# A change to a kernel

A Trainium2 kernel in raw Bass. Each change is traced through the code before it is run; then its result is given, and at the end why.

## The inputs

From the reference program:

~~~python
D_MODEL = 1024
BATCH = 1
SEQ = 2048
DEPTH = 2
N_META = 16
BLOCK = 128
ROPE_THETA = 10000.0
NORM_EPS = 1e-6
NEG_INF = -1e30
A_HEADS = 16
A_KV_HEADS = 2
A_HEAD_DIM = D_MODEL // A_HEADS
A_GROUP = A_HEADS // A_KV_HEADS
A_WINDOW = 128
A_Q_W = A_HEADS * A_HEAD_DIM
A_KV_W = A_KV_HEADS * A_HEAD_DIM
A_QKV = A_Q_W + 2 * A_KV_W
B_HEADS = 16
B_NOPE = 64
B_ROPE = 32
B_V = 64
B_Q_RANK = D_MODEL // 4
B_KV_RANK = D_MODEL // 8
B_IN = B_Q_RANK + B_KV_RANK + B_ROPE
N_GROUPS = 4
EXPERTS_PER_GROUP = 8
N_EXPERTS = N_GROUPS * EXPERTS_PER_GROUP
TOP_K = 2
D_EXPERT = D_MODEL // 4
MOE_BLOCK = 128
N_A_LAYERS = (DEPTH + 1) // 2
N_B_LAYERS = DEPTH // 2
kernel_name = "hybrid_swa_sink_mla_hier_moe_meta"
_drawn_inputs = setup_inputs
def setup_inputs(seed: int = 0) -> dict:
    key = jax.random.key(seed)
    ks = iter(jax.random.split(key, 32))
    f32 = jnp.float32
    def nrm(shape):
        return jax.random.normal(next(ks), shape, f32)
    def dense(shape, fan_in):
        return nrm(shape) * (fan_in ** -0.5)
    def gain(shape):
        return 1.0 + 0.02 * nrm(shape)
    return {
        "x": nrm((BATCH, SEQ, D_MODEL)),
        "meta_tokens": nrm((N_META, D_MODEL)),
        "attn_norm": gain((DEPTH, D_MODEL)),
        "ffn_norm": gain((DEPTH, D_MODEL)),
        "final_norm": gain((D_MODEL,)),
        "a_w_qkv": dense((N_A_LAYERS, D_MODEL, A_QKV), D_MODEL),
        "a_b_qkv": 0.02 * nrm((N_A_LAYERS, A_QKV)),
        "a_sinks": 0.5 * nrm((N_A_LAYERS, A_HEADS)),
        "a_w_o": dense((N_A_LAYERS, A_Q_W, D_MODEL), A_Q_W),
        "a_b_o": 0.02 * nrm((N_A_LAYERS, D_MODEL)),
        "b_w_in": dense((N_B_LAYERS, D_MODEL, B_IN), D_MODEL),
        "b_q_norm": gain((N_B_LAYERS, B_Q_RANK)),
        "b_kv_norm": gain((N_B_LAYERS, B_KV_RANK)),
        "b_w_uq": dense((N_B_LAYERS, B_Q_RANK, B_HEADS * (B_NOPE + B_ROPE)), B_Q_RANK),
        "b_w_ukv": dense((N_B_LAYERS, B_KV_RANK, B_HEADS * (B_NOPE + B_V)), B_KV_RANK),
        "b_w_o": dense((N_B_LAYERS, B_HEADS * B_V, D_MODEL), B_HEADS * B_V),
        "moe_w_group": dense((DEPTH, D_MODEL, N_GROUPS), D_MODEL),
        "moe_b_group": 0.01 * nrm((DEPTH, N_GROUPS)),
        "moe_w_router": dense((DEPTH, D_MODEL, N_EXPERTS), D_MODEL),
        "moe_b_router": 0.01 * nrm((DEPTH, N_EXPERTS)),
        "moe_w_gate": dense((DEPTH, N_EXPERTS, D_MODEL, D_EXPERT), D_MODEL),
        "moe_w_up": dense((DEPTH, N_EXPERTS, D_MODEL, D_EXPERT), D_MODEL),
        "moe_w_down": dense((DEPTH, N_EXPERTS, D_EXPERT, D_MODEL), D_EXPERT),
    }
def setup_inputs(seed=0):
    import zlib
    import numpy as np
    out = dict(_drawn_inputs(seed))
    spreads = {}
    factors = {'final_norm': 2.877,
     'a_sinks': 6.854,
     'b_q_norm': 5.696,
     'b_kv_norm': 6.176,
     'moe_b_group': 3.599}
    for name, (base, spread) in spreads.items():
        noise = np.random.default_rng([zlib.crc32(name.encode()), seed]).standard_normal(out[name].shape)
        drawn = base * np.exp(spread * noise) if base else spread * noise
        out[name] = __import__('jax').numpy.asarray(drawn.astype(out[name].dtype))
    for name, factor in factors.items():
        out[name] = (out[name] * factor).astype(out[name].dtype)
    return out
~~~

## The kernel

This version passes the check below. Parts that the changes do not touch are left out, as marked.

~~~python
import math
from contextlib import ExitStack
import concourse.bass as bass
import numpy as np
from concourse import mybir
F32 = mybir.dt.float32
F32R = mybir.dt.float32r
BF16 = mybir.dt.bfloat16
I32 = mybir.dt.int32
U32 = mybir.dt.uint32
ALU = mybir.AluOpType
ACT = mybir.ActivationFunctionType
# ... lines 13 to 17 left out
META = 16
NT = 1 + SEQ // P
# ... lines 20 to 22 left out
HEADS, HD = 16, 64
QW, KVW = HEADS * HD, 2 * HD
# ... lines 25 to 32 left out
GROUPS, PER, EXPERTS = 4, 8, 32
# ... lines 34 to 66 left out
def over_steps(eng, first, last, loop_from, loop_to, body, unroll=2):
    for c in range(first, loop_from):
# ... lines 69 to 75 left out
class Space:
    def __init__(self, nc, ctx, tag):
        self.nc, self.ctx, self.tag, self.taken = nc, ctx, tag, []
        ctx.callback(self.release)
    def release(self):
        self.nc.clear_and_free_semaphores(self.taken)
# ... lines 82 to 86 left out
    def sem(self, name):
        self.taken.append(self.nc.alloc_semaphore(f"{self.tag}_{name}"))
        return self.taken[-1]
# ... lines 90 to 99 left out
def attention_a(nc, io, dram):
    with ExitStack() as ctx:
# ... lines 102 to 149 left out
        consts, early = s.sem("consts"), s.sem("early")
# ... lines 151 to 186 left out
        with nc.Block() as block:
            @block.sync
            def _(sp):
                sp.dma_start(ident[:, :], io["ident"]).then_inc(early, 16)
                sp.dma_start(gcol[:, :], io["gain_a"]).then_inc(early, 16)
# ... lines 192 to 220 left out
                for k in range(4):
                    for g in range(2):
                        at = META * (2 * k + g)
                        sp.dma_start(vmeta[at:at + META, k, HD * g:HD * g + HD], v[0:META, 0, HD * g:HD * g + HD]).then_inc(vm_ready, 16)
# ... lines 225 to 280 left out
            def _(act):
# ... lines 282 to 309 left out
                def job(p, k):
# ... lines 311 to 317 left out
                act.wait_ge(early, 32)
# ... lines 319 to 324 left out
                for k in range(PAIRS):
                    job(-1, k)
                    if k == 5:
                        square(2)
                for q in range(NP + 3):
# ... lines 330 to 336 left out
                    job(n, k)
# ... lines 338 to 363 left out
            def _(dve):
# ... lines 365 to 380 left out
                def job(p, k):
# ... lines 382 to 404 left out
                dve.wait_ge(early, 32)
# ... lines 406 to 416 left out
                for k in range(2, 8, 2):
                    job(-2, k)
                for k in range(PAIRS):
                    job(-1, k)
                for q in range(NP + 4):
# ... lines 422 to 438 left out
                    job(n, k)
# ... lines 440 to 455 left out
            def _(pe):
                pe.wait_ge(early, 32)
# ... lines 458 to 500 left out
                def job(p, k):
# ... lines 502 to 517 left out
                for p in (-2, -1):
                    for k in range(PAIRS):
                        job(p, k)
                for q in range(NP + 4):
# ... lines 522 to 535 left out
                    job(n, k)
# ... lines 537 to 574 left out
def project_and_route(nc, io, dram, keep, layer):
    with ExitStack() as ctx:
        s = Space(nc, ctx, f"pr{layer}")
        first = layer == 0
# ... lines 579 to 619 left out
        both = s.sb("both", [P, 2, EXPERTS], BF16)
# ... lines 621 to 632 left out
        NCONST = 9 if first else 8
        w_in = s.sems("w_in", 4)
        w_high, w_split = s.sem("w_high"), s.sem("w_split")
        NCLEAR = 4 if first else 1
# ... lines 637 to 663 left out
        with nc.Block() as block:
            @block.sync
            def _(sp):
                sp.dma_start(o[:, 0, :], dram["oT"][0:P, :]).then_inc(o_in[0], 16)
                for c in range(DC):
                    if c >= 4:
                        sp.wait_ge(w_split, c - 3)
                    if first:
                        for g in range(2):
                            at = QW // 2 * g + HD * c
                            sp.dma_start(wo[HD * g:HD * g + HD, c % 4, :], io["a_w_o"][0, at:at + HD, :]).then_inc(w_in[c % 4], 16)
# ... lines 675 to 687 left out
                if first:
# ... lines 689 to 694 left out
                def load(i):
# ... lines 696 to 701 left out
                    if not first:
# ... lines 703 to 723 left out
            def _(pool):
# ... lines 725 to 739 left out
                def step(i):
                    if i.turn is None and i.c == 0 and first:
# ... lines 742 to 748 left out
                    if i.back(-1).live() and first:
# ... lines 750 to 761 left out
            def _(act):
# ... lines 763 to 771 left out
                for c in range(DC):
                    act.wait_ge(w_in[c % 4], 16 * (2 if first else 1) * (c // 4 + 1))
# ... lines 774 to 797 left out
            def _(dve):
# ... lines 799 to 812 left out
                def route(j):
# ... lines 814 to 848 left out
                    nc.vector.tensor_tensor(both[:, j.slot, :], hot[:, j.slot, 0, :], hot[:, j.slot, 1, :], ALU.add).then_inc(chosen, 1)
# ... lines 850 to 873 left out
                def step(i):
# ... lines 875 to 885 left out
                    if i.live():
                        for b in range(2):
                            dve.wait_ge(projected, i.count(2, 1 + b))
                            if b == 0:
                                if first:
# ... lines 891 to 909 left out
            def _(pe):
# ... lines 911 to 930 left out
                def step(i):
# ... lines 932 to 945 left out
                    if k.live():
# ... lines 947 to 949 left out
                        nc.tensor.matmul(RK[:, 0:EXPERTS], tri[:, 0:P], both[:, k.slot, :], start=True, stop=True)
                        nc.tensor.matmul(RK[:, EXPERTS:2 * EXPERTS], tri[:, P:2 * P], both[:, k.slot, :], start=True, stop=True).then_inc(ranked, 1)
# ... lines 952 to 984 left out
        U = s.ps("U", [P, 2, 512])
# ... lines 986 to 1205 left out
def combine_and_project_b(nc, io, dram, keep):
    with ExitStack() as ctx:
# ... lines 1208 to 1270 left out
        with nc.Block() as block:
# ... lines 1272 to 1475 left out
            def _(pe):
                pe.wait_ge(consts, 16 * NCONST)
                def step(i):
# ... lines 1479 to 1490 left out
                        for cc in range(DC):
                            last = nc.tensor.matmul(B[:, 2, 0:B_IN], xT[:, cc, :], win[:, cc, :], start=(cc == 0), stop=(cc == DC - 1))
                        last.then_inc(latent, 1)
                    j = i.back(1)
                    if j.live():
                        pe.wait_ge(cn_ready, j.count(1, 1))
                        pe.wait_ge(kpe_ready, j.count(1, 1))
                        if j.after(2):
                            pe.wait_ge(qT_act, j.back(2).count(2, 1))
                        for cc in range(3):
                            nc.tensor.transpose(B[:, 3, P * cc:P * cc + P], cn[:, j.slot, P * cc:P * cc + P], ident[:, :])
                        nc.tensor.transpose(B[0:ROPE, 3, 3 * P:4 * P], kpe[:, j.slot, :], ident[:, :]).then_inc(cflipped, 1)
                        pe.wait_ge(cT_ready, j.count(1, 1))
                        for b in range(2):
                            if j.after(2):
                                pe.wait_ge(qT_act if b else qT_dve, j.back(2).count(2, 2 if b else 1))
                            for cc in range(4):
                                at = P * (4 * b + cc)
                                last = nc.tensor.matmul(B[:, 4 + b, P * cc:P * cc + P], wuk[:, at:at + P], cT[:, 2, :], start=True, stop=True)
                            last.then_inc(kp, 1)
                        for b in range(2):
                            if j.after(2):
                                if b == 0:
                                    pe.wait_ge(qT_dve, j.back(2).count(2, 2))
                                else:
                                    pe.wait_ge(v_dve, j.back(1).count(1, 1))
                            elif j.after(1) and b == 1:
                                pe.wait_ge(v_dve, 1)
                            last = nc.tensor.matmul(B[:, 6 + b, :], cT[:, 2, :], wuv[:, 512 * b:512 * b + 512], start=True, stop=True)
                            last.then_inc(vp, 1)
                        for b in range(3):
                            if b == 0:
                                pe.wait_ge(x_act, i.count(1, 1) if i.live() else NT)
                            if b == 1:
                                pe.wait_ge(x_dve, i.count(1, 1) if i.live() else NT)
                            if b == 2:
                                pe.wait_ge(c_ready, i.count(1, 1) if i.live() else NT)
                            for cc in range(2):
                                last = nc.tensor.matmul(B[:, b, :], cT[:, cc, :], wuq[:, cc, 512 * b:512 * b + 512], start=(cc == 0), stop=(cc == 1))
                            last.then_inc(qp, 1)
                    k = i.back(2)
                    if k.live():
                        pe.wait_ge(roped, k.count(1, 1))
                        for a in range(4):
                            if j.live():
                                pe.wait_ge((cT_ready, k_act, k_dve, v_act)[a], j.count(1, 1))
                            else:
                                pe.wait_ge((qT_act, qT_dve)[a % 2], k.count(2, -1 + a // 2))
                            for hh in range(4):
                                n = 4 * a + hh
                                last = nc.tensor.transpose(B[0:QD, 3 + a, P * hh:P * hh + P], q[:, k.slot, QD * n:QD * n + QD], ident[:, :])
                            last.then_inc(qflipped, 1)
                over_steps(pe, 0, 2 + NT, 4, NT - 1, step, unroll=4)
def attention_b(nc, io, dram):
    PAIRS = HEADS // 2
    CK = 4
    NG = (NT - 1) // 4
    RING = 4
    def tiles_of(g):
        return range(4 * g + 1, 4 * g + 5)
    def chunks_of(t):
        pieces = [(0, META)] + [(META + P * (b - 1), P) for b in range(1, t + 1)]
        return [(pieces[c][0], sum(n for _, n in pieces[c:c + CK])) for c in range(0, t + 1, CK)]
    units = []
    for p in range(PAIRS):
        for g in range(NG):
            units += [(p, g, b) for b in [*range(1, 4 * g + 5), 0]]
        units.append((p, NG, 0))
    NU = len(units)
    PU = NU // PAIRS
    opens = {(p, g): U for U, (p, g, b) in reversed(list(enumerate(units)))}
    closes = {(p, g): U for U, (p, g, b) in enumerate(units)}
    def on_dve(U):
        p, g, b = units[U]
        return 0 < g < NG and b > 0 and (U - opens[p, g]) % 5 in (1, 3)
    scans = []
    for p in range(PAIRS):
        for g in range(NG):
            for t in ([0] if g == 0 else []) + list(tiles_of(g)):
                scans += [(p, g, h, t, c) for c in range(len(chunks_of(t))) for h in range(2)]
    work = {U: [] for U in range(-1, NU + 8)}
    taken = 0
    for U in range(-1, NU):
        while taken < len(scans) and taken < (12 if U < 0 else min(2 * U + 44, 4 * U + 18)):
            scan = scans[taken]
            work[U].append(("scan", *scan))
            taken += 1
            if taken == len(scans) or scans[taken][:2] != scan[:2]:
                p, g = scan[:2]
                at = work[U] if U < 0 else work[U + 1]
                at.append(("reduce", p, g))
                if g == 0:
                    at.append(("shift", p, NG, 0))
                at += [("shift", p, g, h) for h in range(2)]
                assert U < 0 or U + 1 < opens[p, g]
    for (p, g), U in closes.items():
        work[U + 2 if g == NG else U + 4].append(("early" if g == NG else "divide", p, g))
    jobs = [(U, job) for U in range(-1, NU + 8) for job in work[U] if job[0] != "reduce"]
    index = {job: j for j, (U, job) in enumerate(jobs)}
    shifts = [job for U, job in jobs if job[0] == "shift"]
    shift_count = {job[1:]: k + 1 for k, job in enumerate(shifts)}
    def pv_count(U):
        return sum(1 for _, g, _ in units[:U + 1] if g < NG)
    pv_counts = [pv_count(U) for U in range(NU)]
    dve_adds = [sum(1 for V in range(U + 1) if on_dve(V)) for U in range(NU)]
    pool_adds = [sum(1 for V in range(U + 1) if units[V][1] < NG and not on_dve(V)) for U in range(NU)]
    with ExitStack() as ctx:
        s = Space(nc, ctx, "ab")
        ident = s.sb("ident", [P, P])
        identb = s.sb("identb", [P, P], BF16)
        mask = s.sb("mask", [P, P], BF16)
        maskT = s.sb("maskT", [P, P], BF16)
        ones = s.sb("ones", [P, HD])
        q_hi, q_lo = s.sb("q_hi", [QD + 1, 2, 2, ROWS], F32R), s.sb("q_lo", [QD, 2, 2, ROWS], F32R)
        k_hi, k_lo = s.sb("k_hi", [QD + 1, 2, 2, KEYS], F32R), s.sb("k_lo", [QD, 2, 2, KEYS], F32R)
        v = s.sb("v", [P, 2, 2, NT, HD])
        pT = s.sb("pT", [P, RING, 2, 512])
        acc = s.sb("acc", [P, 2, 2, 512])
        acc2 = s.sb("acc2", [P, 2, 2, 512])
        mx = s.sb("mx", [P, 2, NT, NG + 1])
        m = s.sb("m", [P, 2, NT])
        den = s.sb("den", [P, 512])
        o = s.sb("o", [P, 2, 512])
        o0 = s.sb("o0", [P, P])
        S = s.ps("S", [P, 2, 2, 512])
        O = s.ps("O", [P, 2, 512])
        W = s.ps("W", [P, 2, 512])
        consts = s.sem("consts")
        cleared = s.sem("cleared")
        raw_in = s.sems("raw_in", 2)
        v_in = s.sems("v_in", 2)
        high, low = s.sem("high"), s.sem("low")
        filled, emptied = s.sem("filled"), s.sem("emptied")
        m_ready = s.sem("m_ready")
        shifted = s.sem("shifted")
        scored = s.sem("scored")
        exped = s.sem("exped")
        summed = s.sem("summed")
        added_dve, added_pool = s.sem("added_dve"), s.sem("added_pool")
        merged = s.sem("merged")
        o_ready = s.sem("o_ready")
        o_out = s.sems("o_out", 2)
        o0_ready = s.sem("o0_ready")
        o0_out = s.sem("o0_out")
        def first_tile(U):
            p, g, b = units[U]
            return 0 if g == NG else max(4 * g + 1, b)
        def width(U):
            p, g, b = units[U]
            return P if g == NG else P * (4 * g + 5 - first_tile(U))
        def depth(U):
            return P if units[U][2] > 0 else META
        def raw_count(p):
            return 16 * (6 + 4 * (p // 2))
        def split_piece(p, i):
            g, kind, h = i // 4, i // 2 % 2, i % 2
            if kind == 0:
                cols = slice(P * (4 * g + 1) if g else 0, P * (4 * g + 5))
                return q_hi[0:QD, p % 2, h, cols], q_lo[0:QD, p % 2, h, cols]
            cols = slice(META + 512 * g if g else 0, META + 512 * (g + 1))
            r = QD if p < 2 else HD
            return k_hi[0:r, p % 2, h, cols], k_lo[0:r, p % 2, h, cols]
        with nc.Block() as block:
            @block.sync
            def _(sp):
                def load(p):
                    b = p % 2
                    if p >= 2:
                        sp.wait_ge(scored, PU * (p - 1))
                    for h in range(2):
                        sp.dma_start(k_lo[0:HD, b, h, :].bitcast(F32), dram["kT"][2 * p + h]).then_inc(raw_in[b], 16)
                        if p < 2:
                            sp.dma_start(k_lo[HD:QD, b, h, :].bitcast(F32), dram["kpeT"]).then_inc(raw_in[b], 16)
                        sp.dma_start(q_lo[:, b, h, :].bitcast(F32), dram["qT"][2 * p + h]).then_inc(raw_in[b], 16)
                    if p >= 2:
                        sp.wait_ge(summed, pv_counts[PU * (p - 1) - 1])
                        sp.wait_ge(filled, index["early", p - 2, NG] + 1)
                    for h in range(2):
# ... lines 1669 to 1676 left out
                for U in range(-1, NU + 8):
                    if U >= PU and U % PU == 0 and U // PU + 1 < PAIRS:
                        load(U // PU + 1)
                    for kind, p, *at in work[U]:
                        if kind == "divide":
                            g = at[0]
                            sp.wait_ge(o_ready, NG * p + g + 1)
                            sp.dma_start(oT[:, 4 * g + 1:4 * g + 5, P * p:P * p + P],
                                         o[:, g % 2, :].rearrange("r (n t) -> r n t", t=P)).then_inc(o_out[g % 2], 16)
                        if kind == "early":
                            sp.wait_ge(o0_ready, p + 1)
                            sp.dma_start(oT[:, 0, P * p:P * p + P], o0[:, :]).then_inc(o0_out, 16)
                for b in range(2):
                    sp.wait_ge(o_out[b], 16 * PAIRS * NG // 2)
                sp.wait_ge(o0_out, 16 * PAIRS)
            @block.gpsimd
            def _(pool):
# ... lines 1694 to 1705 left out
                def add(U):
                    p, g, b = units[U]
                    G, n, r = (NG * p + g) % 2, width(U), depth(U)
                    pool.wait_ge(exped, U + 1)
                    to = acc[0:r, G, :, 512 - n:512]
                    if U == opens[p, g]:
                        if NG * p + g >= 2:
                            before = (p, g - 2) if g >= 2 else (p - 1, g + 2)
                            pool.wait_ge(filled, index[("divide", *before)] + 1)
# ... lines 1715 to 1727 left out
                for U in range(NU):
                    p, u = divmod(U, PU)
                    if units[U][1] < NG and not on_dve(U):
                        add(U)
                    if p == 0 and u in (0, 1, 2, 3, 5, 6, 7, 8, 14, 15, 16, 17):
                        lower(0, 4 + (0, 1, 2, 3, 5, 6, 7, 8, 14, 15, 16, 17).index(u))
# ... lines 1734 to 1736 left out
            def _(act):
# ... lines 1738 to 1743 left out
                for U in range(NU):
# ... lines 1745 to 1747 left out
                    if U >= RING:
                        V = U - RING
                        if units[V][1] == NG:
                            act.wait_ge(filled, index["early", units[V][0], NG] + 1)
# ... lines 1752 to 1762 left out
            def _(dve):
                dve.wait_ge(cleared, 1)
                def scan(j, p, g, h, t, c):
                    n = chunks_of(t)[c][1]
                    dve.wait_ge(filled, j + 1)
                    nc.vector.reduce_max(mx[:, h, t, c:c + 1], W[:, j % 2, 0:n], AX.X).then_inc(emptied, 1)
# ... lines 1769 to 1774 left out
                def shift(j, p, g, h):
                    dve.wait_ge(filled, j + 1)
                    if g == NG:
                        for k in range(2):
                            last = nc.vector.tensor_scalar(q_hi[QD:QD + 1, p % 2, k, 0:P], W[QD:QD + 1, j % 2, P * k:P * k + P], -1.0, None, ALU.mult)
                            if k == 0:
                                last.then_inc(shifted, 1)
                    else:
                        last = nc.vector.tensor_scalar(q_hi[QD:QD + 1, p % 2, h, P * (4 * g + 1):P * (4 * g + 5)], W[QD:QD + 1, j % 2, :], -1.0, None,
                                                       ALU.mult)
                        last.then_inc(shifted, 1)
                    dve.drain().then_inc(emptied, 1)
                def divide(j, p, g):
                    G = NG * p + g
                    dve.wait_ge(filled, j + 1)
                    dve.wait_ge(summed, pv_counts[closes[p, g]])
                    if G >= 2:
                        dve.wait_ge(o_out[g % 2], 16 * (G // 2))
                    nc.vector.reciprocal(den[:, :], W[:, j % 2, :]).then_inc(emptied, 1)
                    dve.drain()
                    nc.vector.tensor_tensor(o[:, g % 2, :], O[:, g % 2, :], den[:, :], ALU.mult).then_inc(o_ready, 1)
                def early(j, p):
                    dve.wait_ge(filled, j + 1)
                    if p >= 1:
                        dve.wait_ge(o0_out, 16 * p)
                    nc.vector.reciprocal(den[:, 0:P], W[:, j % 2, P:2 * P])
                    dve.drain()
                    nc.vector.tensor_tensor(o0[:, :], W[:, j % 2, 0:P], den[:, 0:P], ALU.mult).then_inc(o0_ready, 1)
                    dve.drain().then_inc(emptied, 1)
                def add(U):
                    p, g, b = units[U]
                    G, n = (NG * p + g) % 2, width(U)
                    dve.wait_ge(exped, U + 1)
                    to = acc2[:, G, :, 512 - n:512]
                    if U == opens[p, g] + 1:
                        if NG * p + g >= 2:
                            dve.wait_ge(merged, NG * p + g - 1)
# ... lines 1812 to 1815 left out
                for U in range(-1, NU + 8):
                    for job in work[U]:
                        kind, *at = job
                        if kind == "scan":
                            scan(index[job], *at)
                        if kind == "reduce":
                            reduce(*at)
                        if kind == "shift":
                            shift(index[job], *at)
                        if kind == "divide":
                            divide(index[job], *at)
                        if kind == "early":
                            early(index[job], at[0])
                    if 1 <= U <= NU and on_dve(U - 1):
                        add(U - 1)
            @block.tensor
            def _(pe):
                pe.wait_ge(consts, 16 * 4)
                pe.wait_ge(cleared, 1)
                def score(U):
                    p, g, b = units[U]
                    n, at = width(U), P * first_tile(U)
                    kb = slice(META + P * (b - 1), META + P * b) if b else slice(0, P)
                    if U == opens[p, g]:
                        pe.wait_ge(low, 16 * p + 4 * (g % NG + 1))
                        pe.wait_ge(shifted, shift_count[p, g, 0 if g == NG else 1])
                    if U >= 2:
                        pe.wait_ge(exped, U - 1)
                    diagonal = g == NG or b >= 4 * g + 1
                    for h in range(2):
                        to, qs = S[:, U % 2, h, 0:n], slice(at, at + n)
                        nc.tensor.matmul(to, k_hi[:, p % 2, h, kb], q_hi[:, p % 2, h, qs], start=True, stop=False)
                        nc.tensor.matmul(to, k_hi[0:QD, p % 2, h, kb], q_lo[:, p % 2, h, qs], start=False, stop=False)
                        last = nc.tensor.matmul(to, k_lo[:, p % 2, h, kb], q_hi[0:QD, p % 2, h, qs], start=False, stop=not diagonal)
                        if diagonal:
                            last = nc.tensor.matmul(S[:, U % 2, h, 0:P], identb[:, :], maskT[:, :], start=False, stop=True)
                    last.then_inc(scored, 1)
                def room(j):
                    if j >= 2:
                        pe.wait_ge(emptied, j - 1)
                def scan(j, p, g, h, t, c):
                    lo, n = chunks_of(t)[c]
                    pe.wait_ge(high, 16 * p + 4 * (g + 1))
                    room(j)
                    diagonal = c == len(chunks_of(t)) - 1
                    last = nc.tensor.matmul(W[:, j % 2, 0:n], q_hi[0:QD, p % 2, h, P * t:P * t + P], k_hi[0:QD, p % 2, h, lo:lo + n],
                                            start=True, stop=not diagonal)
                    if diagonal:
                        d = min(P, n)
                        last = nc.tensor.matmul(W[:, j % 2, n - d:n], identb[:, :], mask[:, 0:d], start=False, stop=True)
                    last.then_inc(filled, 1)
                def shift(j, p, g, h):
                    pe.wait_ge(m_ready, NG * p + g % NG + 1)
                    room(j)
                    for k in range(2 if g == NG else 4):
                        one = m[:, k, 0:1] if g == NG else m[:, h, 4 * g + 1 + k:4 * g + 2 + k]
                        last = nc.tensor.transpose(W[:, j % 2, P * k:P * k + P], one.to_broadcast([P, P]), ident[:, :])
                    last.then_inc(filled, 1)
                def divide(j, p, g):
                    G = NG * p + g
                    pe.wait_ge(merged, G + 1)
                    room(j)
                    for h in range(2):
                        last = nc.tensor.matmul(W[HD * h:HD * h + HD, j % 2, :], ones[:, :], acc[:, G % 2, h, :], start=True, stop=True)
                    last.then_inc(filled, 1)
                def early(j, p):
                    U = closes[p, NG]
                    pe.wait_ge(exped, U + 1)
                    pe.wait_ge(v_in[p % 2], 32 * (p // 2 + 1))
                    room(j)
                    for h in range(2):
                        weights = pT[0:META, U % RING, h, 0:P]
                        nc.tensor.matmul(W[HD * h:HD * h + HD, j % 2, 0:P], v[0:META, p % 2, h, 0, :], weights, start=True, stop=True)
                        last = nc.tensor.matmul(W[HD * h:HD * h + HD, j % 2, P:2 * P], ones[0:META, :], weights, start=True, stop=True)
                    last.then_inc(filled, 1)
                def attend(U):
                    p, g, b = units[U]
                    n, r, G = width(U), depth(U), NG * p + g
                    pe.wait_ge(exped, U + 1)
                    if U == opens[p, g]:
                        pe.wait_ge(v_in[p % 2], 32 * (p // 2 + 1))
                        if G >= 2:
                            pe.wait_ge(o_ready, G - 1)
                    for h in range(2):
# ... lines 1900 to 1920 stand in the diff
        return nc.values_load(counts[0:1, at], min_val=0, max_val=2 * KEYS)
    with nc.If(count(slice(EXPERTS, EXPERTS + 1)) > 0):
        with nc.Fori(0, EXPERTS) as e:
            n = count(bass.ds(e, 1))
            with nc.If(n > CAP):
                with nc.Fori(0, OVER) as b:
                    with nc.If(n > b * P + CAP):
                        expert_block(nc, io, dram, layer, e, e * STRIDE + b * P + CAP)
def expert_block(nc, io, dram, layer, e, start):
    with ExitStack() as ctx:
        s = Space(nc, ctx, f"eb{layer}")
        ident = s.sb("ident", [P, P])
        wg = s.sb("wg", [P, DC, FE])
        wu = s.sb("wu", [P, DC, FE])
        wd = s.sb("wd", [P, FC, D])
        slot = s.sb("slot", [P, 2], I32)
        x = s.sb("x", [P, D])
        xT = s.sb("xT", [P, DC, P])
        act_g = s.sb("act_g", [P, FC, P])
        hT = s.sb("hT", [P, FC, P])
        y = s.sb("y", [P, D])
        T = s.ps("T", [P, 2, 512])
        G = s.ps("G", [P, 512])
        U = s.ps("U", [P, 512])
        Y = s.ps("Y", [P, 2, 512])
        ident_in, slot_in, gu_in, d_in, x_in = (s.sem(n) for n in ("ident_in", "slot_in", "gu_in", "d_in", "x_in"))
        flipped, copied, gated, silued, h_ready, downed, y_ready, y_out = (
            s.sem(n) for n in ("flipped", "copied", "gated", "silued", "h_ready", "downed", "y_ready", "y_out"))
        def of_expert(t):
            return t[bass.ds(e, 1)].rearrange("a p n -> (a p) n")
        with nc.Block() as block:
            @block.sync
            def _(sp):
                sp.dma_start(slot[:, :], dram["slot"][bass.ds(start, P), :]).then_inc(slot_in, 16)
                sp.dma_start(ident[:, :], io["ident"]).then_inc(ident_in, 16)
                for w, name in ((wg, "moe_w_gate"), (wu, "moe_w_up")):
                    sp.dma_start(w[:, :, :].rearrange("p c f -> p (c f)"),
                                 of_expert(io[name][layer].rearrange("e (p c) f -> e p (c f)", c=DC))).then_inc(gu_in, 16)
                sp.dma_start(wd[:, :, :].rearrange("p c f -> p (c f)"),
                             of_expert(io["moe_w_down"][layer].rearrange("e (p c) f -> e p (c f)", c=FC))).then_inc(d_in, 16)
            @block.gpsimd
            def _(pool):
                pool.wait_ge(slot_in, 16)
                pool.indirect_dma_start(x[:, :], None, dram["xn"], bass.IndirectOffsetOnAxis(ap=slot[:, 0:1], axis=0)).then_inc(x_in, 16)
                pool.wait_ge(y_ready, 2)
                pool.indirect_dma_start(dram["y"], bass.IndirectOffsetOnAxis(ap=slot[:, 1:2], axis=0), y[:, :], None,
                                        bounds_check=2 * ROWS - 1, oob_is_err=False).then_inc(y_out, 16)
                pool.wait_ge(y_out, 16)
            @block.scalar
            def _(act):
                for b in range(2):
                    act.wait_ge(flipped, b + 1)
                    nc.scalar.copy(xT[:, 4 * b:4 * b + 4, :].rearrange("p c t -> p (c t)"), T[:, b, :]).then_inc(copied, 1)
                act.wait_ge(gated, 1)
                nc.scalar.activation(act_g[:, :, :].rearrange("p c t -> p (c t)"), G[:, 0:FC * P], ACT.Silu).then_inc(silued, 1)
                act.wait_ge(downed, 1)
                nc.scalar.copy(y[:, 0:512], Y[:, 0, :]).then_inc(y_ready, 1)
            @block.vector
            def _(dve):
                dve.wait_ge(silued, 1)
                nc.vector.tensor_tensor(hT[:, :, :].rearrange("p c t -> p (c t)"), act_g[:, :, :].rearrange("p c t -> p (c t)"),
                                        U[:, 0:FC * P], ALU.mult).then_inc(h_ready, 1)
                dve.wait_ge(downed, 2)
                nc.vector.tensor_copy(y[:, 512:D], Y[:, 1, :]).then_inc(y_ready, 1)
            @block.tensor
            def _(pe):
                pe.wait_ge(ident_in, 16)
                pe.wait_ge(x_in, 16)
                for b in range(2):
                    for c in range(4 * b, 4 * b + 4):
                        last = nc.tensor.transpose(T[:, b, P * (c % 4):P * (c % 4) + P],
                                                   x[:, :].rearrange("p (q c) -> p c q", c=DC)[:, c, :], ident[:, :])
                    last.then_inc(flipped, 1)
                pe.wait_ge(gu_in, 32)
                pe.wait_ge(copied, 2)
                for w, out in ((wg, G), (wu, U)):
                    for k in range(FC):
                        for c in range(DC):
                            last = nc.tensor.matmul(out[:, P * k:P * k + P], w[:, c, :].rearrange("p (q k) -> p k q", k=FC)[:, k, :], xT[:, c, :],
                                                    start=(c == 0), stop=(c == DC - 1))
# ... lines 2001 to 2092 left out
def program(nc, io, out):
    dram = {}
    def scratch(name, shape, dt=F32):
        dram[name] = nc.dram_tensor(f"scratch_{name}", shape, dt, kind="Internal").ap()
# ... lines 2097 to 2157 left out
def kernel(**inputs):
# ... lines 2159 to 2166 left out
    io = {k[3:]: nc.dram_tensor(k, a.shape, mybir.dt.from_np(a.dtype), kind="ExternalInput").ap() for k, a in arrays.items()}
    out = nc.dram_tensor("out", (1, SEQ, D), F32, kind="ExternalOutput").ap()
# ... lines 2169 to 2171 left out
~~~

## The check

Each version is built for the chip and then run in the instruction-level simulator with its race detector on. The run must end, and the outputs must be finite and agree with the reference within bounds. A version can fail by a data race, a semaphore race, a deadlock, NaN or inf, wrong values, a read of memory that it has not written, or a refusal by the build. The simulator fills memory that was never written with NaN and refuses most reads of bytes that still belong to an earlier tile. The race detector takes semaphore waits and drains, with what follows from them, as order. Queue order serves between TensorE's matmuls and transposes, except in the row-tile case below; on another engine it does not order a compute instruction's write after an earlier compute instruction's read, whatever the distance. It also counts as data races, when nothing orders them, two engines on one PSUM bank and 32-partition quadrant, reads included; two matmuls from different row tiles of one tiling mode into one bank and quadrant; and two Pool instructions in which different Q7 cores both read or both write the same 16 partitions, the cores being counted from each operand's start partition. A wait on an engine's compute instruction covers its earlier compute instructions. Most reads of SBUF or PSUM bytes last written under another tensor's name are refused, padding included.

## Change 1, to the kernel above

~~~diff
--- before.py
+++ after.py
@@ -1900,21 +1900,25 @@
                         last = nc.tensor.matmul(O[HD * h:HD * h + HD, G % 2, 512 - n:512], v[0:r, p % 2, h, b, :], pT[0:r, U % RING, h, 0:n],
                                                 start=(U == opens[p, g]), stop=(U == closes[p, g]), skip_group_check=True)
                     last.then_inc(summed, 1)
-                for U in range(-1, NU + 8):
-                    if 0 <= U < NU:
-                        score(U)
-                    for job in work[U]:
-                        kind, *at = job
-                        if kind == "scan":
-                            scan(index[job], *at)
-                        if kind == "shift":
-                            shift(index[job], *at)
-                        if kind == "divide":
-                            divide(index[job], *at)
-                        if kind == "early":
-                            early(index[job], at[0])
-                    if 0 <= U - 2 < NU and units[U - 2][1] < NG:
-                        attend(U - 2)
+                for first in range(-2, NU + 8, 2):
+                    both = (first, first + 1)
+                    for U in both:
+                        if 0 <= U < NU:
+                            score(U)
+                    for U in both:
+                        for job in work.get(U, []):
+                            kind, *at = job
+                            if kind == "scan":
+                                scan(index[job], *at)
+                            if kind == "shift":
+                                shift(index[job], *at)
+                            if kind == "divide":
+                                divide(index[job], *at)
+                            if kind == "early":
+                                early(index[job], at[0])
+                    for U in both:
+                        if 0 <= U - 2 < NU and units[U - 2][1] < NG:
+                            attend(U - 2)
 def experts_beyond(nc, io, dram, keep, layer):
     counts = keep["counts"]
     def count(at):
~~~

### Trace

1. The diff has one hunk, in the `pe` program of `attention_b`.
   - The loop `for U in range(-1, NU + 8)` becomes `for first in range(-2, NU + 8, 2)` with `both = (first, first + 1)`.
   - Both `score` calls come first (PSUM `S`; waits on `low`, `shifted`, `exped`; increments `scored`).
   - The jobs of both units follow (PSUM `W`; increments `filled`; waits on `high`, `emptied`, `m_ready`, `merged`, `exped`, `v_in`). `work.get(U, [])` replaces `work[U]`.
   - Both `attend` calls come last (PSUM `O`; increments `summed`).
   - No buffer, shape or operand changes, and the ACT, DVE, Pool and SP programs keep their order.

2. Range and coverage. `PAIRS` is 8. With `NT` = 17, `NG` is 4. Units per p are 5 + 9 + 13 + 17 + 1 = 45, so `PU` = 45 and `NU` = 360. The old loop ran U from -1 to 367. The new pairs run (-2,-1), (0,1), …, (366,367). Only U = -2 is new; `work` has no such key, so `get` returns an empty list, and neither `score` nor `attend` fires there. Every unit and job is still issued exactly once.

3. Job order. Could `index[job]` stop matching the order in which PE increments `filled`? Jobs are numbered by ascending U, and within a pair the first unit's jobs come before the second's. The counts behind `filled` and `room(j)` keep their sequence, and so do the two banks `W[:, j % 2]`. The numbering holds.

4. The `S` slots. Does scoring two units ahead overwrite a bank that ACT still reads? `score(U)` keeps `if U >= 2: pe.wait_ge(exped, U - 1)`. In pair (2,3), `score(2)` waits for 1 and `score(3)` for 2. Those are the exps of units 0 and 1, which are the previous holders of `S[:, 0]` and `S[:, 1]`. The reuse is guarded.

5. The `exped` wait against ACT's ring. Could ACT be waiting for an `attend` that now sits behind the second `score`? `score(first + 1)` needs the exp of unit first - 1. ACT's guard for that unit concerns V = first - 5 (`V = U - RING`, `RING` = 4). For the printed early branch, that unit's early job is in `work[V + 2]` = `work[first - 3]`, in the preceding pair. `attend(first - 5)` runs at U = first - 3, also in the preceding pair. ACT's other branch is left out, but an attend of V would already be issued. No cycle arises here.

6. The wait at a group's opening. `score(U)` also has
   `if U == opens[p, g]:` … `pe.wait_ge(shifted, shift_count[p, g, 0 if g == NG else 1])`.
   `shifted` is incremented by DVE's `shift`, which begins with `dve.wait_ge(filled, j + 1)`, and that increment comes from PE's own `shift` job. The PE shift job must therefore be issued before the opening score. The old loop relied on `assert U < 0 or U + 1 < opens[p, g]`: a shift in `work[U + 1]` falls at least one trip before the opening. With pairs, the question is whether a shift sits at opens - 1 while opens is odd, since both then share a pair and the score goes first.

7. Scan counts for p = 0. `chunks_of(t)` gives ceil((t + 1) / 4) chunks.
   - g = 0 has tiles 0 to 4 with 1, 1, 1, 1, 2 chunks: 6, times two heads is 12 scans.
   - g = 1 has tiles 5 to 8 with 2, 2, 2, 3 chunks: 9, times two is 18, so 30 in total.
   - `opens[0, 0]` = 0 and `opens[0, 1]` = 5.

8. Placement for p = 0. At U = -1 the limit is 12, so g = 0 finishes and its reduce and shifts go to `work[-1]`: (0, 4, 0), (0, 0, 0), (0, 0, 1), with counts 1, 2, 3. Pair (-2,-1) runs them before `score(0)`, so the first opening is safe. For U >= 0 the limit is min(2U + 44, 4U + 18): 18 at U = 0, 22 at 1, 26 at 2, 30 at 3. At U = 3, `taken` reaches 30, the next scan belongs to (0, 2), and `at = work[U + 1]` is `work[4]`. The shifts (0, 1, 0) and (0, 1, 1) land there with counts 4 and 5. The assertion holds, since 4 < 5, so the build-time schedule raises nothing.

9. The trip first = 4, `both` = (4, 5). PE issues `score(4)`, then `score(5)`. Unit 5 is `opens[0, 1]`, and its wait is `shifted` >= 5. Only three shifts have been issued by PE, all from `work[-1]`, so `shifted` can be at most 3. The jobs of `work[4]`, which hold the fourth and fifth shift, stand after this wait on the same PE program. DVE cannot produce the missing increments: its `shift` for (0, 1, 0) waits for a `filled` value that PE has not reached.

10. Can another increment satisfy it? In DVE's `shift`, either branch adds one to `shifted` per shift job (for `g == NG` only at `k == 0`). The printed PE, SP and ACT lines do not touch `shifted`, and m_ready or reduce cannot replace it. The preceding `low` wait on 8 does not matter: if met, PE blocks at the next line; if not, it blocks there.

11. What stops around it. ACT can exp unit 4 at most and then lacks `scored` for unit 5. DVE waits for `filled`, and Pool soon waits for `exped`. Trips first = 0 and first = 2 hold no opening beyond unit 0, so PE does get this far.

12. Weighing. The reordered accesses checked in `S` and `W` keep their waits, so no race or uninitialised read is found before the stop. The self-wait of PE at `score(5)` on a shift behind it is reached on every schedule. The forecast is a deadlock in the first layer-B attention, at unit 5.

Verdict before the run: it deadlocks (chance of passing: 2 in 100).

### Result

The version deadlocked.

~~~text
DeadlockException: Deadlock detected!
simulate(): machine quiescent with 7 timeline(s) still parked — deadlock:
  Core 0: DVE waits for PE, PE waits for DVE.
  The program has branches, so an instruction said to be still to come may never run.
  Core 0: DVE is stuck at I-16858 (TensorScalarPtr, kernel.py:1783): ab_filled (Sem109) is 33 and must be >= 34. PE I-19303 (Matmult, kernel.py:1872) would add 1, but comes 11 instructions after I-19291, where PE is stuck; 798 more instructions would add to it.
  Core 0: PE is stuck at I-19291 (EventSemaphore, just before kernel.py:1847): ab_shifted (Sem112) is 3 and must be >= 5. DVE I-16858 (TensorScalarPtr, kernel.py:1783) would add 1, but DVE is stuck at it; 68 more instructions would add to it.
  Core 0: SP is stuck at I-13735 (DMACopy, kernel.py:1684): ab_o_ready (Sem119) is 0 and must be >= 1. DVE I-16909 (TensorTensor, kernel.py:1795) would add 1, but comes 28 instructions after I-16858, where DVE is stuck; 31 more instructions would add to it.
  Core 0: PL is stuck at I-13922 (TensorCopy, kernel.py:1715): ab_exped (Sem114) is 5 and must be >= 6. ACT I-15148 (Activation, kernel.py:1758) would add 1, but comes 1 instruction after I-15147, where ACT is stuck; 354 more instructions would add to it.
  Core 0: ACT is stuck at I-15147 (EventSemaphore, just before kernel.py:1758): ab_scored (Sem113) is 5 and must be >= 6. PE I-19297 (Matmult, kernel.py:1849) would add 1, but comes 6 instructions after I-19291, where PE is stuck; 354 more instructions would add to it.
~~~

## Trying a fix

Step 9 found it: PE is stuck before line 1847 with `ab_shifted` 3 of 5, while DVE at line 1783 lacks `ab_filled` 34 (33 reached), owed by PE's later shift. A repair must issue `work[4]` before `score(5)`; splitting such pairs does so without renumbering jobs.

~~~diff
--- before.py
+++ after.py
@@ -1901,6 +1901,9 @@
                                                 start=(U == opens[p, g]), stop=(U == closes[p, g]), skip_group_check=True)
                     last.then_inc(summed, 1)
+                trips = []
                 for first in range(-2, NU + 8, 2):
-                    both = (first, first + 1)
+                    apart = first + 1 in opens.values() and any(job[0] == "shift" for job in work.get(first, []))
+                    trips += [(first,), (first + 1,)] if apart else [(first, first + 1)]
+                for both in trips:
                     for U in both:
                         if 0 <= U < NU:
~~~

Trip (4, 5) becomes two trips in the old order, so both shifts precede `score(5)`. By the scan limits, later groups place their shifts at least three units before their openings, so every other pair stays joined. Exps needed by second scores depend on attends, adds and jobs of earlier trips. Job numbering and totals stay. The remaining risk is a left-out `low` or merge wait that ties an odd opening to jobs behind it; this seems unlikely. Chance of passing: 90 in 100.

The patched version passed the check.

The pass confirms that one split, the pair (4, 5), ends the deadlock; the patched version was not run on a chip. It cures the fault and gives up joint scoring of units 4 and 5 alone; the other 184 pairs stay. The cause's "must issue `work[4]` before `score(5)`" is too strong: its two shifts suffice. The forecast's exp argument rests partly on a guess at ACT's left-out lines. No other printed place needs mending.

## Why change 1 failed

The code sets the rule: DVE adds to `shifted` only after PE's own `shift` job has raised `filled`, so that job must precede the group's opening score in PE's program. Before the change, unit 4's jobs preceded `score(5)`; the assertion's margin held for single trips. A chip would hang too, since the waits are circular; the Trainium skill's page "Debugging Trainium Hangs" lists unsatisfiable waits as a cause.

The trace in hindsight. Steps 6 to 9 decided it: the self-wait, the scan counts and the pair (4, 5).

Step 5 is false in "= `work[first - 3]`, in the preceding pair", said of the attend too. The preceding pair is (first - 2, first - 1); U = first - 3 lies in (first - 4, first - 3). With first = 6, where V is unit 1, that is U = 3 in (2, 3), while the preceding pair is (4, 5). The order it argues for still holds.

Step 10 is false in "The printed PE, SP and ACT lines do not touch `shifted`": PE's `score` waits on it. None of those lines increments it.

Step 5 left ACT's other branch open because its lines are left out; the pass of the patched version, which keeps the other pairs joined, shows no deadlock through it. The result settles the `low` doubt of step 10: PE is stuck on `shifted`. It also confirms step 11, with `exped` at 5.

To carry over. When a loop of one engine is regrouped so that several trips' consumers run before those trips' producers, check each wait that closes through another engine on that same engine's later job, and recompute any schedule margin (here `U + 1 < opens[p, g]`) in units of the new group.
